# A change to a kernel

A Trainium2 kernel in raw Bass. Each change is traced through the code before it is run; then its result is given, and at the end why.

## The inputs

From the reference program:

~~~python
D_MODEL = 1024
BATCH = 1
SEQ = 256
DEPTH = 1
DEC_BATCH = 8
DEC_SEQ = 1
PAST_LEN = 2048
PAGE_SIZE = 128
A_HEADS = 8
HEAD_DIM = 64
A_WIDTH = A_HEADS * HEAD_DIM
PATTERNS = ((128, 1), (512, 4), (2048, 16))
MAX_WINDOW = 2048
BLOCK = 128
NUM_BUCKETS = 32
MAX_DISTANCE = 2048
SCALE = HEAD_DIM ** -0.5
NEG = -1e30
R_HEADS = 8
R_HEAD = 64
R_WIDTH = R_HEADS * R_HEAD
DECAY_LORA = 64
AAA_LORA = 64
GATE_LORA = 128
GN_EPS = 64e-5
N_RWKV_COLS = 3 * R_WIDTH + DECAY_LORA + AAA_LORA + GATE_LORA
N_IN_COLS = 3 * A_WIDTH + N_RWKV_COLS + 2 * D_MODEL
N_EXPERTS = 32
TOP_K = 4
D_EXPERT = D_MODEL
SWIGLU_LIMIT = 7.0
SWIGLU_ALPHA = 1.702
MOE_BLOCK = 128
RMS_EPS = 1e-6
kernel_name = 'dilated_rwkv7_moe_hybrid_step'
_drawn_inputs = setup_inputs
def setup_inputs(seed: int = 0) -> dict:
    key = jax.random.key(seed)
    ks = iter(jax.random.split(key, 40))
    nrm = lambda shape, scale: jax.random.normal(next(ks), shape, jnp.float32) * scale
    wbuf = min(MAX_WINDOW, PAST_LEN)
    L = DEPTH
    return {
        'x_prompt': nrm((BATCH, SEQ, D_MODEL), 1.0),
        'x_sample': nrm((DEC_BATCH, DEC_SEQ, D_MODEL), 1.0),
        'cache_k': nrm((L, DEC_BATCH, wbuf, A_HEADS, HEAD_DIM), 1.0),
        'cache_v': nrm((L, DEC_BATCH, wbuf, A_HEADS, HEAD_DIM), 1.0),
        'state_wkv': nrm((L, DEC_BATCH, R_HEADS, R_HEAD, R_HEAD), 0.3),
        'state_shift': nrm((L, DEC_BATCH, N_RWKV_COLS), 1.0),
        'rel_bias': nrm((NUM_BUCKETS, A_HEADS), 0.3),
        'ln1': 1.0 + nrm((L, D_MODEL), 0.01),
        'w_in': nrm((L, D_MODEL, N_IN_COLS), D_MODEL ** -0.5),
        'rwkv_mu': jax.random.uniform(next(ks), (L, N_RWKV_COLS), jnp.float32),
        'w0': jax.random.uniform(next(ks), (L, R_WIDTH), jnp.float32, -4.0, 1.0),
        'w_decay_up': nrm((L, DECAY_LORA, R_WIDTH), 0.5 * DECAY_LORA ** -0.5),
        'a0': nrm((L, R_WIDTH), 0.1),
        'w_a_up': nrm((L, AAA_LORA, R_WIDTH), AAA_LORA ** -0.5),
        'w_g_up': nrm((L, GATE_LORA, R_WIDTH), GATE_LORA ** -0.5),
        'k_k': 0.85 + nrm((L, R_WIDTH), 0.05),
        'k_a': 1.0 + nrm((L, R_WIDTH), 0.05),
        'r_k': nrm((L, R_HEADS, R_HEAD), 0.1),
        'gn_w': 1.0 + nrm((L, R_WIDTH), 0.01),
        'gn_b': nrm((L, R_WIDTH), 0.01),
        'w_branch_a': nrm((L, A_WIDTH, D_MODEL), A_WIDTH ** -0.5),
        'w_branch_b': nrm((L, R_WIDTH, D_MODEL), R_WIDTH ** -0.5),
        'w_out': nrm((L, D_MODEL, D_MODEL), D_MODEL ** -0.5),
        'ln2': 1.0 + nrm((L, D_MODEL), 0.01),
        'w_router': nrm((L, D_MODEL, N_EXPERTS), D_MODEL ** -0.5),
        'b_router': nrm((L, N_EXPERTS), 0.01),
        'w_gate_up': nrm((L, N_EXPERTS, D_MODEL, 2 * D_EXPERT), D_MODEL ** -0.5),
        'b_gate_up': nrm((L, N_EXPERTS, 2 * D_EXPERT), 0.01),
        'w_down': nrm((L, N_EXPERTS, D_EXPERT, D_MODEL), D_EXPERT ** -0.5),
        'b_down': nrm((L, N_EXPERTS, D_MODEL), 0.01),
        'ln_f': 1.0 + nrm((D_MODEL,), 0.01),
    }
def setup_inputs(seed=0):
    import zlib
    import numpy as np
    out = dict(_drawn_inputs(seed))
    spreads = {}
    factors = {'ln1': 2.77,
     'gn_w': 21.521,
     'gn_b': 36.812,
     'b_gate_up': 23.156,
     'b_down': 64.0,
     'ln_f': 166.049,
     'ln2': 4.089,
     'b_router': 4.273}
    for name, (base, spread) in spreads.items():
        noise = np.random.default_rng([zlib.crc32(name.encode()), seed]).standard_normal(out[name].shape)
        drawn = base * np.exp(spread * noise) if base else spread * noise
        out[name] = __import__('jax').numpy.asarray(drawn.astype(out[name].dtype))
    for name, factor in factors.items():
        out[name] = (out[name] * factor).astype(out[name].dtype)
    return out
~~~

## The kernel

This version passes the check below. Parts that the changes do not touch are left out, as marked.

~~~python
import concourse.bass as bass
from concourse import mybir
from contextlib import ExitStack
import numpy as np
F32 = mybir.dt.float32
I32 = mybir.dt.int32
ALU = mybir.AluOpType
ACT = mybir.ActivationFunctionType
AX = mybir.AxisListType
D = 1024
S = 256
NB = 8
T = S + NB
ROWS = [128, 128, NB]
NM = len(ROWS)
KD = D // 128
H = 8
# ... lines 18 to 24 left out
NE = 32
FE = 1024
SLOT = 64
OWN = NB
FREE = SLOT - OWN
PASSES = -(-S // FREE)
# ... lines 31 to 38 left out
P_LN1, P_MU, P_W0, P_A0, P_KK, P_KA, P_RK, P_GW, P_GB, P_N = 0, 8, 22, 26, 30, 34, 38, 42, 46, 50
CONSTS = (("ident", 128), ("ones", 128), ("slots", 128), ("idstack", 64), ("quad", 72), ("head_sum", 128), ("head_mean", 128),
          ("lo8", 128), ("up8", 128), ("up16", 128), ("up32", 128), ("strict", 128), ("incl", 128), ("neg_incl", 128), ("before", 128))
# ... lines 42 to 47 stand in the diff
    same = lambda n: p // n == c // n
    m = {
        "ident": p == c, "ones": p >= 0 * c, "head_sum": same(64), "head_mean": same(64) / 64.0,
        "lo8": same(8) & (c < p), "up8": same(8) & (p < c), "up16": same(16) & ~same(8) & (p < c),
        "up32": same(32) & ~same(16) & (p < c), "strict": same(32) & (p < c), "incl": same(32) & (p <= c),
        "neg_incl": -1.0 * (same(32) & (p <= c)), "before": p < c, "slots": 0 * p + np.where(c % SLOT < OWN, -0.5, c % SLOT - OWN + 1),
# ... lines 54 to 64 left out
    def count(d):
# ... lines 66 to 69 left out
    for dist, rows in ((dist_p, H), (dist_s, NB * H)):
# ... lines 71 to 76 left out
def psum_jobs():
    jobs = ["ln1T"] + [f"hT{m}{g}" for m in range(NM) for g in range(2)]
    pr = lambda first, last: [f"pr{n}" for n in range(first, last + 1)]
# ... lines 80 to 89 left out
    for k in ("A8", "Aub", "Auk", "A2", "A2T", "Brk", "X1T", "A4", "Brb", "X", "XT", "LX", "X2", "X2T", "LX2", "AV", "MT"):
        jobs += [f"{k}{par}" for par in range(2)]
        if k == "A2T":
            jobs += pr(41, 41)
    jobs += [f"HG{par}{m}" for par in range(2) for m in range(2)]
    jobs += [f"{k}{r}" for k in ("Y0", "Rp") for r in range(2)]
    jobs += STATE_JOBS
# ... lines 97 to 105 stand in the diff
MORDER = (2, 0, 1)
GROUPS = range(7)
GC = 6
def build(nc, A, O):
    jobs = psum_jobs()
# ... lines 111 to 118 stand in the diff
        def sem(name):
            return ctx.enter_context(nc.semaphore(name))
        RING = sb("ring", 24576)
        WORK = sb("work", 28600)
        PS = [ctx.enter_context(nc.psum_tensor(f"ps{b}", [128, 512], F32)) for b in range(8)]
        def view(base, off, *dims):
            n = int(np.prod(dims))
            v = base[:, off:off + n]
            if len(dims) > 1:
                names = "abcd"[:len(dims)]
                v = v.rearrange("p (" + " ".join(names) + ") -> p " + " ".join(names),
                                **{k: d for k, d in zip(names[1:], dims[1:])})
            return v
# ... lines 132 to 137 left out
        C = {n: view(WORK, at, w) for (n, w), at in zip(CONSTS, starts)}
# ... lines 139 to 188 left out
        mixT = view(WORK, 17576, KD, T)
# ... lines 190 to 220 left out
        natB = view(RING, 20480 + 3072, 2, 512)
        aA, aAT, aL1T, aL2T, aAuk, aBrk, aBrb, aA2, aA2T, aI, aIm = arr
        AV = aL1T
        HG = view(RING, 1024 * 10, 2, 2, 4, 128)
        TT = view(RING, 0, NCH, 4, 64)
        Zc = view(RING, 1024 * 4, NCH, 4, 64)
        stc = [view(RING, 1024 * 8 + 256 * i, 4, 64) for i in range(NCH)]
# ... lines 228 to 234 stand in the diff
        UNIT = [view(RING, 4096 * 5, 4096), view(RING, 4096 * 2, 4096), view(RING, 4096 * 3, 4096), view(WORK, KEPT, 4096),
                view(WORK, 13256, 4096), view(RING, 4096 * 4, 4096), view(WORK, 24504, 4096), view(RING, 0, 4096),
                view(RING, 4096, 4096), view(WORK, 4616, 4096)]
        acc = view(WORK, 4616, NM, D)
# ... lines 239 to 246 left out
        eps2, sq2, rs2, lss2, most, thr, marks = [kept(n) for n in (1, 3, 3, 1, 1, PASSES, PASSES)]
# ... lines 248 to 250 left out
        h2 = view(WORK, 10184, NM, D)
        h2T = view(WORK, 17576, KD, T)
        ln2b = view(WORK, 20448, D)
# ... lines 254 to 267 left out
        sqh = place(2, 2)
# ... lines 269 to 283 left out
        XG = place(2, 4, 2, SLOT)
        actT = place(4, 128)
        yS = place(512)
        selg = place(2, 128)
        lgT = sg[:, 0:264]
        place = places(12232, 13256)
        selgT_e = [place(256), selgT]
        selg_e = [selg, place(2, 128)]
# ... lines 292 to 295 left out
        full = [sem(f"bank{b}_full") for b in range(8)]
        evac = [sem(f"bank{b}_evacuated") for b in range(8)]
        SEM = {}
        def S_(name):
            if name not in SEM:
                SEM[name] = sem(name)
            return SEM[name]
        def take(eng, job):
            eng.wait_ge(full[bank[job]], turn[job])
        def after(eng, *names):
            for job in names:
                eng.wait_ge(evac[bank[job]], turn[job])
        def psum(job, *dims, parts=128):
            return view(PS[bank[job]], 0, *dims)[:parts]
        class Chain:
# ... lines 311 to 316 left out
            def free(self, ins, job):
                ins.then_inc(evac[bank[job]], 1)
                self.eng.wait_ge(evac[bank[job]], turn[job])
            def ready(self, ins, name, n=1):
                ins.then_inc(S_(name), 1)
                self.eng.wait_ge(S_(name), n)
# ... lines 323 to 328 left out
        def _(sp):
            def load(dst, src, name):
                sp.dma_start(dst, src).then_inc(S_(name), 16)
            def wait_pe(job):
                sp.wait_ge(full[bank[job]], turn[job])
# ... lines 334 to 339 left out
            def load_win(i, part=""):
                c0, n = {"": (0, 768), "a": (0, 384), "b": (384, 384), "but last": (0, 640)}[part]
                src = A["w_in"][0, :, GROUPS[i] * 768 + c0:GROUPS[i] * 768 + c0 + n].rearrange("(k p) n -> p k n", p=128)
# ... lines 343 to 361 left out
            def load_cached(dst, src, b, name):
                for t, n, first, step in cuts:
                    rows = src[0, b, first:first + step * (n - 1) + 1:step].rearrange("s h d -> s (h d)")
# ... lines 365 to 374 left out
            sp.wait_ge(S_("pool_early"), 1)
# ... lines 376 to 379 left out
            sp.wait_ge(S_("st_qn"), 16)
# ... lines 381 to 393 left out
            for m in range(2):
                sp.dma_start(O["pk"][0, 0, m * 128:(m + 1) * 128].rearrange("s h d -> s (h d)"), kn[:, m, :]).then_inc(S_("st_out"), 16)
            sp.dma_start(O["sk"][0, :, 0].rearrange("b h d -> b (h d)"), kn[:NB, 2, :]).then_inc(S_("st_out"), 16)
            for b in range(4, NB):
                sp.wait_ge(S_("s_red"), b - 3)
# ... lines 399 to 401 left out
            for m in range(2):
                sp.dma_start(O["pv"][0, 0, m * 128:(m + 1) * 128].rearrange("s h d -> s (h d)"), vn[:, m, :]).then_inc(S_("st_out"), 16)
            sp.dma_start(O["sv"][0, :, 0].rearrange("b h d -> b (h d)"), vn[:NB, 2, :]).then_inc(S_("st_out"), 16)
            wait_pe("pr17")
            load_win(4)
            for v in range(4):
                sp.wait_ge(S_("s_red"), v + 5)
# ... lines 409 to 420 left out
            load(last_win, A["w_in"][0, :, 41 * 128:42 * 128].rearrange("(k p) n -> p k n", p=128), "ld_win_1")
            wait_pe("s7")
            sp.wait_ge(S_("st_sv"), 16)
            for vh in range(2):
                for b in range(NB):
# ... lines 426 to 436 stand in the diff
                        if n == 3:
# ... lines 438 to 461 stand in the diff
                for g in range(2):
                    sp.wait_ge(S_("y"), 2 * m + g + 1)
                    sp.dma_start(O["yp"][0, m * 128:(m + 1) * 128, g * 512:(g + 1) * 512], acc[:, m, g * 512:(g + 1) * 512]).then_inc(S_("st_y"), 16)
            sp.wait_ge(S_("st_y"), 16 * 4)
        @block.scalar
        def _(act):
            A_ = Chain(act, "act_step")
            def evacuate(job, dst, src, func=ACT.Copy, **kw):
                take(act, job)
                A_.free(nc.scalar.activation(dst, src, func, **kw), job)
# ... lines 472 to 480 left out
            for m in range(NM):
# ... lines 482 to 484 left out
                for c in range(4):
                    ins = nc.scalar.activation(hT[:, 4 + c, m * 128:m * 128 + n], psum(job, 4, n)[:, c], ACT.Copy,
                                               scale=parT[:, P_LN1 + 4 + c:P_LN1 + 5 + c])
# ... lines 488 to 611 left out
            A_(nc.scalar.activation(lss[:1], eps[:1], ACT.Sqrt))
            evacuate("wkv", wkvn[:64], psum("wkv", 4, 128, parts=64))
            for c in range(4):
                after(act, f"mu{c}")
                A_.ready(nc.scalar.activation(e4w[:, c, :], YT[:, c, :], ACT.Square), "y_sq", c + 1)
            for c in range(4):
# ... lines 618 to 651 stand in the diff
                m = MORDER[i]
                n = ROWS[m]
                act.wait_ge(S_("sel_r"), i + 1)
                A_.ready(nc.scalar.activation(rexp[:n, m, :], lgt[:n, m, 0:NE], ACT.Exp, bias=ngm[:n, m:m + 1]), "r_exp", i + 1)
            route_exp(0)
            route_exp(1)
            evacuate("lo1", lgT[:, 128 + NB:256 + NB], psum("lo1", 128))
            act.wait_ge(S_("gate_s_full"), 1)
# ... lines 660 to 669 stand in the diff
                    A_(nc.scalar.activation(XG[:, h_, :, e_, 0:OWN], h2T[:, 4 * h_:4 * h_ + 4, S:T], ACT.Copy))
            gathered(0, 1, BX)
            act.wait_ge(S_("gateT_full"), 1)
            A_(nc.scalar.activation(selgT[0:NE], PS[BX][0:NE, 0:256], ACT.Copy))
            nc.scalar.activation(selgT[64:64 + NE], PS[BX][0:NE, 0:256], ACT.Copy).then_inc(S_("selgT_out"), 1)
            act.wait_ge(S_("npass"), 1)
            nc.scalar.activation(lss2[:1], lss2[:1], ACT.Copy).then_inc(S_("y_out"), 1)
            passes = act.value_load(npass[0:1, 0:1], min_val=1, max_val=PASSES)
            def sigmoid(it):
                act.wait_ge(S_("gt"), it + 1)
                nc.scalar.activation(sg, gt, ACT.Sigmoid, scale=ALPHA).then_inc(S_("sg"), 1)
            def act_transposed(it):
                act.wait_ge(S_("actT_full"), it + 1)
                nc.scalar.activation(actT, PS[BX][:, :].rearrange("p (c s) -> p c s", c=4), ACT.Copy).then_inc(S_("actT_out"), 1)
            def expert_rows(it, used):
                act.wait_ge(S_("samp_out"), it + 1)
                act.wait_ge(S_("unit_used"), used)
                nc.scalar.activation(yS, PS[BY][:, :], ACT.Copy).then_inc(S_("y_out"), 1)
            def table(func, count):
                nc.scalar.activation(lss2[:1], eps2[:1], func).then_inc(S_("table"), 1)
                act.wait_ge(S_("table"), count)
# ... lines 691 to 704 stand in the diff
                    table(ACT.Sqrt, pr * 2 + 2)
                    expert_rows(pr * 2 + 1, pr * 12 + 22)
            for m in range(2):
# ... lines 708 to 715 stand in the diff
                    A_.ready(nc.scalar.activation(rss, PS[BX][:, 0:1], ACT.Sqrt, bias=eps2, scale=1.0 / D), "samp_rms", 1)
            for g in (1, 0):
                act.wait_ge(S_("y_samp"), 2 - g)
                if g:
                    act.wait_ge(S_("samp_rs"), 1)
                    A_(nc.scalar.activation(accs[64:64 + NB], accs[64:64 + NB], ACT.Copy, scale=rss[64:64 + NB]))
# ... lines 722 to 724 left out
        def _(pool):
            G_ = Chain(pool, "pool_step")
            pool.wait_ge(full[bank["hT21"]], turn["hT21"])
# ... lines 728 to 734 left out
            for a in range(8):
                pool.dma_start(B3[a * 16:a * 16 + 16, :, 128:384],
                               bass.AP(bvec_d.tensor, 127 + a * (NREL - 16), [[NREL - 1, 16], [BROWS * NREL, H], [1, 256]])).then_inc(S_("bias_rows"), 16)
# ... lines 738 to 750 left out
            pool.wait_ge(full[bank["s7"]], turn["s7"])
# ... lines 752 to 781 left out
            def load(dst, src, name):
                pool.dma_start(dst, src).then_inc(S_(name), 16)
# ... lines 784 to 792 left out
            pool.wait_ge(S_("mix"), KD)
# ... lines 794 to 801 left out
            pool.wait_ge(full[bank["ht21"]], turn["ht21"])
# ... lines 803 to 806 left out
            rows = [slice(g * 64, g * 64 + NB) for g in range(2)]
# ... lines 808 to 812 left out
        def _(dve):
# ... lines 814 to 848 left out
            def reduce_b(b):
                dve.wait_ge(S_("pool_prod"), b + 1)
                src = Kb[b % 4].rearrange("p t (h d) -> p t h d", h=H)
# ... lines 852 to 914 left out
            src, dst = scanX, scanY
            for i, reach in enumerate((1, 2, 4, 8, 16)):
                ins = tt(dst[:, :, CH:2 * CH], src[:, :, CH:2 * CH], src[:, :, CH - reach:2 * CH - reach], ALU.add)
                V.ready(ins, "scan_done", 1) if i == 4 else V(ins)
                src, dst = dst, src
# ... lines 920 to 969 left out
            rows = lambda t, pr: t[:, pr].rearrange("p m h t -> p (m h) t")
# ... lines 971 to 1075 left out
            def residual(m, halves=(0, 1)):
                n = ROWS[m]
                a = lambda g: acc[:n, m, g * 512:(g + 1) * 512]
                x = lambda g: h2[:n, m, g * 512:(g + 1) * 512]
                if m == 2:
                    take(dve, "wo2")
                    for j in range(4):
                        ins = tt(a(j % 2), PS[bank["wo2"]][32 * j:32 * j + n, :], x(j % 2) if j < 2 else a(j % 2), ALU.add)
                        V.free(ins, "wo2") if j == 3 else V(ins)
                else:
                    for g in halves:
                        take(dve, f"wo{m}{g}")
                        V.free(tt(a(g), psum(f"wo{m}{g}", 512, parts=n), x(g), ALU.add), f"wo{m}{g}")
            def norm2(i):
                m = MORDER[i]
# ... lines 1091 to 1100 stand in the diff
            def route(i):
                m = MORDER[i]
                n = ROWS[m]
                take(dve, f"ro{m}")
                V.free(tt(lgt[:n, m, 0:NE], psum(f"ro{m}", NE, parts=n), brow_r[:n], ALU.add), f"ro{m}")
                V(v.max(max8[:n, m, :], lgt[:n, m, :]))
                V(v.match_replace(rep[:n, m, :], max8[:n, m, :], lgt[:n, m, :], NEG))
# ... lines 1108 to 1122 stand in the diff
                n = ROWS[m]
                dve.wait_ge(S_("r_exp"), i + 1)
                V(tt(gate[:n, m, :], rexp[:n, m, :], selr[:n, m, :], ALU.mult))
# ... lines 1126 to 1133 stand in the diff
            V.free(v.tensor_copy(h2T[:, 4:KD, 128:256], psum("ht11", 4, 128)), "ht11")
            gates(0)
            route(2)
            dve.wait_ge(S_("gate_s_full"), 1)
            dve.wait_ge(S_("gate_s_out"), 2)
            for q in (0, 64):
                V(v.tensor_copy(gsamp[q:q + NB, 0:NE], PS[BX][q:q + NB, 64:64 + NE]))
            take(dve, "rk")
            for m in range(2):
                V(v.scalar_tensor_tensor(posx[:, m, 0:NE], psum("rk", 3, NE)[:, m, :], 1.0, selr[:, m, :], ALU.add, ALU.mult))
            V.ready(tt(sel, bc(C["slots"].rearrange("p (e s) -> p e s", e=2), 1, 2), bc(posx[:, :, 0:2], 3, SLOT), ALU.is_equal), "sel", 1)
            V.free(v.tensor_reduce(most, psum("rk", 3, NE)[:, 2, :], AX.X, ALU.max), "rk")
# ... lines 1146 to 1157 left out
            def activate(it, used):
                dve.wait_ge(S_("unit_used"), used)
                v.tensor_scalar(gt, PS[BG][:, :], LIMIT, None, ALU.min).then_inc(S_("gt"), 1)
                v.tensor_scalar(up, PS[BU][:, :], LIMIT, -LIMIT, ALU.min, ALU.max).then_inc(S_("up"), 1)
                dve.wait_ge(S_("gt"), it + 1)
                dve.wait_ge(S_("up"), it + 1)
                v.scalar_tensor_tensor(up, up, 1.0, gt, ALU.add, ALU.mult).then_inc(S_("upgt"), 1)
# ... lines 1165 to 1170 left out
            def sample_rows(it):
                dve.wait_ge(S_("y_out"), it + 2)
                dve.wait_ge(S_("samp_out"), it + 1)
                v.scalar_tensor_tensor(accs, yS, gsamp[:, bass.ds(it, 1)], accs, ALU.mult, ALU.add).then_inc(S_("samp_out"), 1)
            with dve.Fori(0, passes) as p:
                with dve.Fori(0, NE // 2) as pair:
# ... lines 1177 to 1183 stand in the diff
                    pick_bias(1, ex0 + 1)
                    for e_ in range(2):
                        for m in range(2):
                            v.tensor_scalar(selg_e[e_][:, m, :], C["slots"], posx[:, m, bass.ds(it0 + e_, 1)],
                                            gate[:, m, bass.ds(ex0 + e_, 1)], ALU.is_equal, ALU.mult).then_inc(S_("selg"), 1)
                    activate(it0, pr * 12 + 14)
                    pick_bias(0, ex0 + 2)
                    it1 = dve.snap(it0 + 1)
                    activate(it1, pr * 12 + 18)
                    sample_rows(it0)
                    sample_rows(it1)
            last = dve.snap(passes * NE)
            dve.wait_ge(S_("samp_out"), last + 1)
# ... lines 1197 to 1204 stand in the diff
                 .then_inc(S_("y"), 1)
            dve.wait_ge(S_("ld_lnf"), 16)
            sum_squares(0)
            dve.wait_ge(S_("rms3"), 1)
            V(v.reciprocal(rs2[:, 0:1], rs2[:, 0:1]))
# ... lines 1210 to 1219 left out
        def _(pe):
            mm = nc.tensor.matmul
            def give(job):
                if turn[job] > 1:
                    pe.wait_ge(evac[bank[job]], turn[job] - 1)
            def done(ins, job):
                ins.then_inc(full[bank[job]], 1)
            def transposes(job, pieces, width, parts=128):
                give(job)
                for n, src in enumerate(pieces):
                    rows = src.shape[0]
                    last = nc.tensor.transpose(PS[bank[job]][:parts, n * width:n * width + rows], src, C["ident"][:rows, :rows])
# ... lines 1232 to 1367 left out
            pe.wait_ge(S_("rk"), 1)
# ... lines 1369 to 1378 left out
            half = lambda r: slice(r * 64, r * 64 + 64)
# ... lines 1380 to 1504 left out
            def late_piece(d, first):
                def between(h):
                    if h % 2 and h // 2 + first < 4:
                        branch("ma", d, wa, oaT, [h // 2 + first])
# ... lines 1509 to 1530 left out
            pe.sem_inc(S_("unit_used"), 2)
# ... lines 1532 to 1538 left out
            for c in range(4):
                pe.wait_ge(S_("obT"), c + 1)
                if c == 2:
                    after(pe, "ma7")
                    pe.sem_inc(S_("unit_used"), 1)
                if c == 3:
                    pe.sem_inc(S_("unit_used"), 2)
                for d in range(KD):
                    if c == 0:
                        give(f"mb{d}")
# ... lines 1549 to 1572 stand in the diff
                    rows = slice(32 * (k % 4), 32 * (k % 4) + NE)
                    last = mm(PS[bank[job]][rows, at:at + n], wr[:, k, :], h2T[:, k, token:token + n], start=k < 4, stop=k >= 4)
                return last
            def gate_scores(m, at):
                n = ROWS[m]
                give(f"ro{m}")
                done(mm(psum(f"ro{m}", NE, parts=n), lgT[:, at:at + n], C["quad"][:, 32:32 + NE], start=True, stop=True), f"ro{m}")
            def bank_free(b):
                pe.wait_ge(evac[b], max(turn[j] for j in jobs if bank[j] == b))
            def open_sum(m, g):
                bank_free(BA[m][g])
                return mm(PS[BA[m][g]][:, :], C["ident"], acc[:, m, g * 512:(g + 1) * 512], start=True, stop=False)
# ... lines 1585 to 1616 stand in the diff
            logits("lo1", 0, 128, 128, range(0, 4))
            open_sum(0, 1)
            after(pe, "ht11")
            done(logits("lo1", 0, 128, 128, range(4, KD)), "lo1")
            give("rk")
            rk = psum("rk", 3, NE)
# ... lines 1623 to 1629 left out
            bank_free(BX)
            nc.tensor.transpose(PS[BX][0:NE, 0:NB], gate[:NB, 2, :], C["ident"][:NB, :NB])
            for g in range(2):
                last = mm(PS[BX][g * 64:g * 64 + 64, 64:64 + NE], C["idstack"][0:NB, 0:64], gate[:NB, 2, :], start=True, stop=True)
            last.then_inc(S_("gate_s_full"), 1)
            pe.wait_ge(S_("samp_x"), 2)
            open_sum(1, 1).then_inc(S_("unit_used"), 1)
# ... lines 1637 to 1644 stand in the diff
                last.then_inc(S_("xg_full"), 1)
            def bias(count, pick, ebias):
                pe.wait_ge(S_("pick"), count)
                for i, g in ((0, 0), (1, 1), (0, 1), (1, 0)):
                    q = slice((2 * i + g) * NE, (2 * i + g + 1) * NE)
                    mm(PS[(BG, BU)[i]][g * 64:g * 64 + 64, :], pick[q, :], ebias[q, :], start=True, stop=False)
# ... lines 1651 to 1665 left out
            pe.wait_ge(S_("xgT_out"), 1)
            pe.wait_ge(S_("gate"), 3)
            for m in range(2):
                last = nc.tensor.transpose(PS[BX][0:NE, m * 128:(m + 1) * 128], gate[:, m, :], C["ident"])
            last.then_inc(S_("gateT_full"), 1)
            pe.sem_inc(S_("actT_out"), 1)
            def combine(selgT_ready, y_ready, selgT):
                pe.wait_ge(S_("selgT_out"), selgT_ready)
                pe.wait_ge(S_("y_out"), y_ready)
                for m in range(2):
# ... lines 1676 to 1698 stand in the diff
                            last = mm(PS[bnk][g * 64:g * 64 + 64, :], lhs,
# ... lines 1700 to 1705 stand in the diff
                    last = nc.tensor.transpose(PS[BX][:, c * 128:(c + 1) * 128], up[:, c:512:4], C["ident"])
                last.then_inc(S_("actT_full"), 1)
            def down(i, e_, landed, ks=range(KD)):
# ... lines 1709 to 1715 stand in the diff
                        last = mm(PS[BY][g * 64:g * 64 + 64, :], lhs, UNIT[n % HOMES][:, w0:w0 + 512], start=k == 0, stop=k == KD - 1)
                    if k % 4 == 3:
                        last.then_inc(S_("unit_used"), 1)
# ... lines 1719 to 1728 stand in the diff
                gate_up(i, 1, pr, landed)
                pe.wait_ge(S_("selgT_out"), pr + 2)
                down(i, 0, landed, range(0, 4))
# ... lines 1732 to 1744 stand in the diff
            pe.wait_ge(S_("selgT_out"), pe.snap(passes * (NE // 2)) + 1)
            pe.wait_ge(S_("y_out"), end + 1)
            for m in range(2):
                for g in range(2):
                    q = slice(g * 64, g * 64 + 64)
                    mm(PS[BA[m][g]][:, :], selgT[q, m * 128:(m + 1) * 128], yS[q, :], start=False, stop=True)\
# ... lines 1751 to 1761 left out
def kernel(**inputs):
# ... lines 1763 to 1767 left out
    A = {n[3:]: nc.dram_tensor(n, a.shape, mybir.dt.from_np(a.dtype), kind="ExternalInput").ap() for n, a in arrays.items()}
# ... lines 1769 to 1772 left out
~~~

## The check

Each version is built for the chip and then run in the instruction-level simulator with its race detector on. The run must end, and the outputs must be finite and agree with the reference within bounds. A version can fail by a data race, a semaphore race, a deadlock, NaN or inf, wrong values, a read of memory that it has not written, or a refusal by the build. The simulator fills memory that was never written with NaN and refuses most reads of bytes that still belong to an earlier tile.

## Change 1, to the kernel above

~~~diff
--- before.py
+++ after.py
@@ -42,6 +42,7 @@
 KEPT = 520
 EARLY = 1672
 HOMES = 10
+SPLIT = (10, 11, 12)
 def shape_constants():
     p = np.arange(128)[:, None]
     c = np.arange(128)[None, :]
@@ -97,9 +98,9 @@
     jobs += ["wkv", "sy"]
     jobs += [f"mu{c}" for c in range(4)] + [f"va{c}" for c in range(4)] + [f"ma{d}" for d in LATE_BRANCH]
     jobs += [f"mb{d}" for d in range(KD)]
-    jobs += ["wo00", "wo2", "wo01", "ht20", "ht21", "wo10", "ht00", "ht01", "wo11", "lo0", "ro2", "ro0", "ht10", "ht11", "lo1", "ro1"]
-    jobs += ["rk"]
     return jobs
+LAST_JOBS = (("wo00", 0), ("wo10", 1), ("wo2", 2), ("wo01", 3), ("ht20", 4), ("ht21", 5), ("los", 6), ("ro2", 7), ("wo11", 0), ("ht00", 4),
+             ("ht01", 5), ("lo0", 6), ("ro0", 7), ("ht10", 0), ("ht11", 4), ("lo1", 6), ("ro1", 7), ("rk", 5))
 STATE_JOBS = ["ma0", "TZ0", "TZ1", "TZ2", "TZ3", "ma1", "st1", "yt1", "st2", "yt2", "ma2", "st3", "yt3", "ma3",
               "TZ4", "TZ5", "TZ6", "TZ7", "yt4", "st4", "st5", "yt7", "yt5", "st6", "yt6", "st7"]
 LATE_BRANCH = range(4, 8)
@@ -111,8 +112,13 @@
     assert len(set(jobs)) == len(jobs)
     bank = {j: n % 8 for n, j in enumerate(jobs)}
     turn = {j: n // 8 + 1 for n, j in enumerate(jobs)}
+    first_last = len(jobs)
+    for j, b in LAST_JOBS:
+        bank[j] = (first_last + b) % 8
+        turn[j] = 1 + sum(bank[other] == bank[j] for other in jobs)
+        jobs.append(j)
     BG, BU, BY, BX = [bank[j] for j in ("lo1", "ro1", "rk", "ht10")]
-    BA = ((bank["ro2"], bank["ro0"]), (bank["lo0"], bank["ht11"]))
+    BA = ((bank["wo2"], bank["wo01"]), (bank["wo10"], bank["ht11"]))
     with ExitStack() as ctx:
         def sb(name, n, dt=F32, parts=128):
             return ctx.enter_context(nc.sbuf_tensor(name, [parts, n], dt))
@@ -228,7 +234,7 @@
         wkvn = view(WORK, 20744, 4, 128)
         wa = view(RING, 12288, 4, D)
         wb = view(RING, 16384, 4, D)
-        wo = view(RING, 0, KD, D)
+        wo = [view(RING, 4096 * g, KD, 512) for g in range(2)]
         YT = view(WORK, 20744 + 6176, 4, T)
         e4w = view(WORK, 20744 + 4096, 4, T)
         dtmp = view(WORK, 20744 + 1024, NCH, 4, 64)
@@ -426,11 +432,12 @@
                     p0 = vh * 64 + b * H
                     load(svec[p0:p0 + H], sv_d[b].rearrange("x (h d) -> h x d", h=H), "ld_svec")
             after(sp, "st7")
-            load(wo, A["w_out"][0].rearrange("(k p) n -> p k n", p=128), "ld_wo")
+            for g in range(2):
+                load(wo[g], A["w_out"][0, :, g * 512:(g + 1) * 512].rearrange("(k p) n -> p k n", p=128), "ld_wo")
             sp.wait_ge(S_("ld_ysn"), 16)
             wgu = A["w_gate_up"][0]
             wdn = A["w_down"][0]
-            def load_pairs(count, first, used, least=1):
+            def load_pairs(count, first, used, halves, least=1):
                 for i in range(count):
                     for x in range(12):
                         n = 12 * i + x
@@ -438,24 +445,29 @@
                             sp.wait_ge(S_("ld_acc"), 48)
                             sp.wait_ge(S_("ld_ln2"), 16)
                             sp.wait_ge(S_("ld_router"), 48)
+                        j, u = 2 * i + (x // 4 if x < 8 else (x - 8) // 2), (x % 4 if x < 8 else x % 2)
+                        rows, per = (wgu, 2) if x < 8 else (wdn, 4)
+                        src = rows[bass.ds(first + j, 1), u * per * 128:(u + 1) * per * 128, :]
+                        if n in SPLIT:
+                            parts = src.rearrange("a (p h j) n -> p h (a j n)", h=2, j=per // 2)
+                            sp.wait_ge(S_("half_used"), halves + SPLIT.index(n) + 1)
+                            sp.dma_start(UNIT[n % HOMES][:, 0:2048], parts[:, 0]).then_inc(S_(f"ld_u{n % HOMES}"), 16)
+                            sp.wait_ge(S_("unit_used"), used + n + 1)
+                            sp.dma_start(UNIT[n % HOMES][:, 2048:4096], parts[:, 1]).then_inc(S_(f"ld_u{n % HOMES}"), 16)
+                            continue
                         sp.wait_ge(S_("unit_used"), used + max(n + 1, least))
-                        if x < 8:
-                            j, u = 2 * i + x // 4, x % 4
-                            src = wgu[bass.ds(first + j, 1), u * 256:(u + 1) * 256, :].rearrange("a (p j) n -> p (a j n)", j=2)
-                        else:
-                            j, u = 2 * i + (x - 8) // 2, x % 2
-                            src = wdn[bass.ds(first + j, 1), u * 512:(u + 1) * 512, :].rearrange("a (p j) n -> p (a j n)", j=4)
+                        src = src.rearrange("a (p j) n -> p (a j n)", j=per)
                         sp.dma_start(UNIT[n % HOMES], src).then_inc(S_(f"ld_u{n % HOMES}"), 16)
             with sp.Fori(0, 3) as t:
-                load_pairs(5, sp.snap(t * 10), sp.snap(t * 60))
-            load_pairs(1, 30, 180)
+                load_pairs(5, sp.snap(t * 10), sp.snap(t * 60), sp.snap(t * 3))
+            load_pairs(1, 30, 180, 9)
             sp.wait_ge(S_("npass"), 1)
             passes = sp.value_load(npass[0:1, 0:1], min_val=1, max_val=PASSES)
             with sp.If(passes > 1):
                 with sp.Fori(1, passes) as p:
                     with sp.Fori(0, 3) as t:
-                        load_pairs(5, sp.snap(t * 10), sp.snap(p * (6 * NE) + t * 60), HOMES)
-                    load_pairs(1, 30, sp.snap(p * (6 * NE) + 180))
+                        load_pairs(5, sp.snap(t * 10), sp.snap(p * (6 * NE) + t * 60), sp.snap(p * 12 + t * 3), HOMES)
+                    load_pairs(1, 30, sp.snap(p * (6 * NE) + 180), sp.snap(p * 12 + 9))
             sp.wait_ge(S_("unit_used"), sp.snap(passes * (6 * NE) + (HOMES + 183 - 6 * NE)))
             load(lnfb, A["ln_f"].unsqueeze(0).broadcast_to([128, D]), "ld_lnf")
             for m in range(2):
@@ -618,34 +630,38 @@
                 evacuate(f"va{c}", e4w[:, c, :], psum(f"va{c}", T), ACT.Sqrt, bias=gn_eps)
             act.dma_start(O["pwkv"][0, 0].rearrange("(c a) v k -> v c a k", a=2),
                           wkvn[:64].rearrange("p c (a k) -> p c a k", a=2)).then_inc(S_("st_out"), 16)
+            def first_square(m):
+                after(act, f"wo{m}0")
+                A_.ready(nc.scalar.activation(h2[:, m, 0:512], acc[:, m, 0:512], ACT.Square, accum_out=sqh[:, m, 0:1]), "sq_half", m + 1)
             def rms2(i):
                 m = MORDER[i]
                 n = ROWS[m]
-                if m == 1:
-                    after(act, "wo10")
-                    A_.ready(nc.scalar.activation(h2[:, m, 0:512], acc[:, m, 0:512], ACT.Square, accum_out=sqh[:, 0, 0:1]), "sq_first", 1)
-                    after(act, "wo11")
+                if m != 2:
+                    after(act, f"wo{m}1")
                     A_(nc.scalar.activation(h2[:, m, 512:D], acc[:, m, 512:D], ACT.Square, accum_out=sq2[:, m:m + 1]))
-                    act.wait_ge(S_("ms_first"), 1)
-                    A_.ready(nc.scalar.activation(rs2[:, m:m + 1], sq2[:, m:m + 1], ACT.Sqrt, bias=sqh[:, 0, 1:2], scale=1.0 / D), "rms2", i + 1)
+                    act.wait_ge(S_("sq_sum"), m + 1)
+                    A_.ready(nc.scalar.activation(rs2[:, m:m + 1], sq2[:, m:m + 1], ACT.Sqrt, bias=sqh[:, m, 1:2], scale=1.0 / D), "rms2", i + 1)
                     return
-                after(act, "wo2" if m == 2 else "wo01")
+                after(act, "wo2")
                 A_(nc.scalar.activation(h2[:n, m, :], acc[:n, m, :], ACT.Square, accum_out=sq2[:n, m:m + 1]))
                 A_.ready(nc.scalar.activation(rs2[:n, m:m + 1], sq2[:n, m:m + 1], ACT.Sqrt, bias=eps2[:n], scale=1.0 / D), "rms2", i + 1)
             def h2_T(m):
                 for g in range(2 if m != 1 else 1):
                     evacuate(f"ht{m}{g}", h2T[:, 4 * g:4 * g + 4, m * 128:m * 128 + ROWS[m]], psum(f"ht{m}{g}", 4, ROWS[m]))
             act.wait_ge(S_("st_out"), 16 * 7)
+            first_square(0)
+            first_square(1)
             rms2(0)
             act.wait_ge(S_("moe_zero"), 1)
             act.wait_ge(S_("h2"), 1)
             for g in range(2):
                 A_.ready(nc.scalar.activation(accs[g * 64:g * 64 + NB], acc[:NB, 2, g * 512:(g + 1) * 512], ACT.Copy), "samp_x", g + 1)
+            h2_T(2)
             rms2(1)
-            h2_T(2)
+            evacuate("los", lgT[:, 128:128 + NB], psum("los", NB))
             h2_T(0)
-            evacuate("lo0", lgT[:, 0:128 + NB], psum("lo0", 128 + NB))
             rms2(2)
+            evacuate("lo0", lgT[:, 0:128], psum("lo0", 128))
             A_(nc.scalar.activation(lss2[:1], eps2[:1], ACT.Exp))
             h2_T(1)
             def route_exp(i):
@@ -660,10 +676,10 @@
             for g in range(2):
                 nc.scalar.activation(gsT[g * 64:g * 64 + NE], PS[BX][0:NE, 0:NB], ACT.Copy).then_inc(S_("gate_s_out"), 1)
             route_exp(2)
-            def gathered(half, count, b):
+            def gathered(half, count, b, c=slice(0, 4)):
                 act.wait_ge(S_("xg_full"), count)
-                nc.scalar.activation(XG[:, half, :, :, OWN:SLOT],
-                                     PS[b][:, :].rearrange("p (c e s) -> p c e s", c=4, e=2)[:, :, :, OWN:SLOT], ACT.Copy)\
+                nc.scalar.activation(XG[:, half, c, :, OWN:SLOT],
+                                     PS[b][:, :].rearrange("p (c e s) -> p c e s", c=4, e=2)[:, c, :, OWN:SLOT], ACT.Copy)\
                   .then_inc(S_("xgT_out"), 1)
             for h_ in range(2):
                 for e_ in range(2):
@@ -691,14 +707,15 @@
             with act.Fori(0, passes) as p:
                 with act.Fori(0, NE // 2) as pair:
                     pr = act.snap(p * (NE // 2) + pair)
-                    gathered(1, pr * 2 + 2, BY)
+                    gathered(1, pr * 3 + 2, BY, slice(0, 2))
+                    gathered(1, pr * 3 + 3, BY, slice(2, 4))
                     table(ACT.Sigmoid, pr * 2 + 1)
                     sigmoid(pr * 2)
+                    act_transposed(pr * 2)
                     act.wait_ge(S_("selgT_full"), pr + 1)
                     nc.scalar.activation(selgT_e[0], PS[BY][:, 0:256], ACT.Copy)
                     nc.scalar.activation(selgT_e[1], PS[BY][:, 256:512], ACT.Copy).then_inc(S_("selgT_out"), 1)
-                    act_transposed(pr * 2)
-                    gathered(0, pr * 2 + 3, BX)
+                    gathered(0, pr * 3 + 4, BX)
                     sigmoid(pr * 2 + 1)
                     expert_rows(pr * 2, pr * 12 + 20)
                     act_transposed(pr * 2 + 1)
@@ -708,8 +725,8 @@
                 for g in range(2):
                     act.wait_ge(S_("cmb_full"), 2 * m + g + 1)
                     A_.ready(nc.scalar.activation(h2[:, m, g * 512:(g + 1) * 512], PS[BA[m][g]][:, :], ACT.Square,
-                                                  accum_out=sqh[:, m, 0:1] if g == 0 else sq2[:, m:m + 1]), "sq_half", 2 * m + g + 1)
-                act.wait_ge(S_("sq_sum"), m + 1)
+                                                  accum_out=sqh[:, m, 0:1] if g == 0 else sq2[:, m:m + 1]), "sq_half", 2 * m + g + 3)
+                act.wait_ge(S_("sq_sum"), m + 3)
                 A_.ready(nc.scalar.activation(rs2[:, m:m + 1], sq2[:, m:m + 1], ACT.Sqrt, bias=sqh[:, m, 1:2], scale=1.0 / D), "rms3", m + 1)
                 if m == 0:
                     act.wait_ge(S_("samp_ms"), 1)
@@ -1091,10 +1108,10 @@
                 n = ROWS[m]
                 dve.wait_ge(S_("rms2"), i + 1)
                 V(v.reciprocal(rs2[:n, m:m + 1], rs2[:n, m:m + 1]))
-                if m == 1:
+                if m != 2:
                     for g in range(2):
                         q = slice(g * 512, (g + 1) * 512)
-                        V.ready(v.scalar_tensor_tensor(h2[:, m, q], acc[:, m, q], rs2[:, m:m + 1], ln2b[:, q], ALU.mult, ALU.mult), "h2", i + 1 + g)
+                        V.ready(v.scalar_tensor_tensor(h2[:, m, q], acc[:, m, q], rs2[:, m:m + 1], ln2b[:, q], ALU.mult, ALU.mult), "h2", 2 * i + g)
                     return
                 V.ready(v.scalar_tensor_tensor(h2[:n, m, :], acc[:n, m, :], rs2[:n, m:m + 1], ln2b[:n], ALU.mult, ALU.mult),
                         "h2", i + 1)
@@ -1108,15 +1125,20 @@
                 V(v.tensor_scalar(ngm[:n, m:m + 1], max8[:n, m, 4:5], -1.0, None, ALU.mult))
                 V.ready(v.tensor_scalar(selr[:n, m, :], rep[:n, m, 0:NE], NEG, None, ALU.is_equal), "sel_r", i + 1)
             dve.wait_ge(S_("ld_acc"), 48)
+            def first_mean(m):
+                dve.wait_ge(S_("sq_half"), m + 1)
+                V.ready(v.tensor_scalar(sqh[:, m, 1:2], sqh[:, m, 0:1], 1.0 / D, 1e-6, ALU.mult, ALU.add), "sq_sum", m + 1)
             residual(0, (0,))
+            residual(1, (0,))
+            first_mean(0)
+            first_mean(1)
             residual(2)
             dve.wait_ge(S_("ld_ln2"), 16)
             norm2(0)
             residual(0, (1,))
             norm2(1)
-            residual(1, (0,))
-            dve.wait_ge(S_("sq_first"), 1)
-            V.ready(v.tensor_scalar(sqh[:, 0, 1:2], sqh[:, 0, 0:1], 1.0 / D, 1e-6, ALU.mult, ALU.add), "ms_first", 1)
+            dve.wait_ge(S_("ld_router"), 48)
+            route(0)
             residual(1, (1,))
             def gates(i):
                 m = MORDER[i]
@@ -1126,8 +1148,6 @@
                 V(v.tensor_reduce(gsum[:n, m:m + 1], gate[:n, m, :], AX.X, ALU.add))
                 V(v.reciprocal(gsum[:n, m:m + 1], gsum[:n, m:m + 1]))
                 V.ready(v.tensor_scalar(gate[:n, m, :], gate[:n, m, :], gsum[:n, m:m + 1], None, ALU.mult), "gate", i + 1)
-            dve.wait_ge(S_("ld_router"), 48)
-            route(0)
             norm2(2)
             route(1)
             take(dve, "ht11")
@@ -1177,7 +1197,7 @@
                     pr = dve.snap(p * (NE // 2) + pair)
                     it0 = dve.snap(pr * 2)
                     ex0 = dve.snap(pair * 2)
-                    dve.wait_ge(S_("xg_full"), it0 + 2)
+                    dve.wait_ge(S_("xg_full"), pr * 3 + 3)
                     for n in range(4):
                         v.tensor_scalar(sel[:, n // 2, n % 2, :], C["slots"][:, 0:SLOT], posx[:, n // 2, bass.ds(it0 + 2 + n % 2, 1)], None,
                                         ALU.is_equal).then_inc(S_("sel_next"), 1)
@@ -1197,8 +1217,8 @@
             V(tt(gt, accs, accs, ALU.mult))
             V.ready(v.tensor_reduce(sqs, gt, AX.X, ALU.add), "samp_sq", 1)
             def sum_squares(m):
-                dve.wait_ge(S_("sq_half"), 2 * m + 1)
-                V.ready(v.tensor_scalar(sqh[:, m, 1:2], sqh[:, m, 0:1], 1.0 / D, 1e-6, ALU.mult, ALU.add), "sq_sum", m + 1)
+                dve.wait_ge(S_("sq_half"), 2 * m + 3)
+                V.ready(v.tensor_scalar(sqh[:, m, 1:2], sqh[:, m, 0:1], 1.0 / D, 1e-6, ALU.mult, ALU.add), "sq_sum", m + 3)
             def norm3(m, g):
                 a = acc[:, m, g * 512:(g + 1) * 512]
                 v.scalar_tensor_tensor(a, PS[BA[m][g]][:, :], rs2[:, m:m + 1], lnfb[:, g * 512:(g + 1) * 512], ALU.mult, ALU.mult)\
@@ -1549,24 +1569,24 @@
                     last = mm(psum(f"mb{d}", T), wb[:, c, d * 128:(d + 1) * 128], YT[:, c, :], start=c == 0, stop=c == 3)
                     if c == 3:
                         done(last, f"mb{d}")
-            pe.wait_ge(S_("ld_wo"), 16)
-            def out_projection(m, g, between=None):
+            pe.wait_ge(S_("ld_wo"), 32)
+            def out_projection(m, g, between={}):
                 job = f"wo{m}{g}"
                 give(job)
                 for k in range(KD):
-                    if between and k == 6:
-                        between()
+                    if k in between:
+                        between[k]()
                     if job == "wo00":
                         pe.wait_ge(S_("mix"), k + 1)
                     last = mm(psum(job, 512), mixT[:, k, m * 128:m * 128 + 128],
-                              wo[:, k, g * 512:(g + 1) * 512], start=k == 0, stop=k == KD - 1)
+                              wo[g][:, k, :], start=k == 0, stop=k == KD - 1)
                 done(last, job)
             def half(rows, u, j):
                 return rows[:, u * 256 + j:u * 256 + 256:2]
             def h2_T(i):
                 m = MORDER[i]
                 for g in range(2):
-                    pe.wait_ge(S_("h2"), i + 1 + (g if m == 1 else 0))
+                    pe.wait_ge(S_("h2"), 2 * i + g if i else 1)
                     transposes(f"ht{m}{g}", [half(h2[:ROWS[m], m, :], 2 * g + c // 2, c % 2) for c in range(4)], ROWS[m])
             def logits(job, at, n, token, ks=range(KD)):
                 for k in ks:
@@ -1585,32 +1605,38 @@
             out_projection(0, 0)
             after(pe, "mb7")
             pe.sem_inc(S_("unit_used"), 2)
+            out_projection(1, 0)
             give("wo2")
             for k in range(4):
                 for j in range(4):
                     kk, g = 2 * k + j // 2, j % 2
-                    last = mm(PS[bank["wo2"]][32 * j:32 * j + NB, :], mixT[:, kk, S:T], wo[:, kk, g * 512:(g + 1) * 512],
+                    last = mm(PS[bank["wo2"]][32 * j:32 * j + NB, :], mixT[:, kk, S:T], wo[g][:, kk, :],
                               start=k == 0, stop=k == 3)
             done(last, "wo2")
-            out_projection(0, 1)
+            def first_half_read():
+                after(pe, "wo2")
+                pe.sem_inc(S_("unit_used"), 1)
+            def sample_logits():
+                pe.wait_ge(S_("ld_router"), 48)
+                after(pe, "ht20", "ht21")
+                give("los")
+                done(logits("los", 0, NB, S), "los")
+            def sample_scores():
+                after(pe, "los")
+                gate_scores(2, 128)
+            out_projection(0, 1, {4: first_half_read})
             h2_T(0)
-            out_projection(1, 0)
-            h2_T(1)
-            def first_logits():
-                pe.wait_ge(S_("ld_router"), 48)
-                after(pe, "ht20", "ht21", "ht00", "ht01")
-                give("lo0")
-                logits("lo0", 128, NB, S)
-                done(logits("lo0", 0, 128, 0), "lo0")
-            out_projection(1, 1, first_logits)
-            after(pe, "lo0")
-            gate_scores(2, 128)
-            gate_scores(0, 0)
+            out_projection(1, 1, {2: sample_logits, 4: lambda: h2_T(1), 5: sample_scores})
+            after(pe, "ht00", "ht01")
+            give("lo0")
+            done(logits("lo0", 0, 128, 0), "lo0")
             after(pe, "wo10")
             open_sum(1, 0)
-            after(pe, "wo10", "wo11")
-            pe.sem_inc(S_("unit_used"), 2)
+            after(pe, "wo11")
+            pe.sem_inc(S_("unit_used"), 1)
             open_sum(0, 0)
+            after(pe, "lo0")
+            gate_scores(0, 0)
             h2_T(2)
             after(pe, "ht10")
             give("lo1")
@@ -1637,8 +1663,8 @@
             pe.wait_ge(S_("sel_r"), 3)
             mm(rk[:, 1, :], C["before"], selr[:, 1, :], start=False, stop=False)
             done(mm(rk[:, 2, :], C["ones"], selr[:, 1, :], start=False, stop=True), "rk")
-            def gather(half, b):
-                for c in range(4):
+            def gather(half, b, cs=range(4)):
+                for c in cs:
                     for m in range(2):
                         last = mm(PS[b][:, c * 128:(c + 1) * 128], h2[:, m, half * 512 + (c // 2) * 256 + c % 2:half * 512 + (c // 2 + 1) * 256:2],
                                   sel[:, m].rearrange("p e s -> p (e s)"), start=m == 0, stop=m == 1)
@@ -1676,23 +1702,34 @@
                     for g in range(2):
                         q = slice(g * 64, g * 64 + 64)
                         mm(PS[BA[m][g]][:, :], selgT[q, m * 128:(m + 1) * 128], yS[q, :], start=False, stop=False)
+            def unit_landed(n, landed):
+                home = n % HOMES
+                transfers = sum(2 if x % 60 in SPLIT else 1 for x in range(home, n + 1, HOMES))
+                pe.wait_ge(S_(f"ld_u{home}"), landed[min(home // 2, 1) + (home > 2)] + 16 * transfers)
             def gate_up(i, e_, pr, landed):
                 for k in range(KD):
                     if e_ and k == 2:
                         act_T(pr * 2 + 1)
                     if e_ and k == 4:
+                        pe.wait_ge(S_("selg"), pr * 4 + 4)
+                        for n in range(4):
+                            last = nc.tensor.transpose(PS[BY][:, n * 128:(n + 1) * 128], selg_e[n // 2][:, n % 2, :], C["ident"])
+                        last.then_inc(S_("selgT_full"), 1)
+                    if e_ and k == 6:
                         pe.wait_ge(S_("actT_out"), pr * 2 + 2)
                         pe.wait_ge(S_("sel_next"), pr * 4 + 4)
                         gather(0, BX)
                     if e_ == 0 and k == 2:
                         pe.wait_ge(S_("y_out"), pr * 2 + 1)
                         pe.wait_ge(S_("samp_out"), pr * 2 + 1)
-                        gather(1, BY)
-                    if e_ == 0 and k % 4 == 0:
-                        pe.wait_ge(S_("xgT_out"), pr * 2 + 1 + k // 4)
+                        gather(1, BY, (0, 1))
+                    if e_ == 0 and k in (0, 4, 6):
+                        pe.wait_ge(S_("xgT_out"), pr * 3 + (1, 2, 3)[max(0, k // 2 - 1)])
+                    if e_ == 0 and k == 4:
+                        gather(1, BY, (2, 3))
                     n, w0 = 12 * i + 4 * e_ + k // 2, (k % 2) * 2048
                     if k % 2 == 0:
-                        pe.wait_ge(S_(f"ld_u{n % HOMES}"), landed[n % HOMES >= 2] + 16 * (n // HOMES + 1))
+                        unit_landed(n, landed)
                     lhs = XG[:, k // 4, k % 4, e_, :]
                     for bnk, base in ((BG, 0), (BU, 1024)):
                         for g in range(2):
@@ -1700,6 +1737,8 @@
                                       UNIT[n % HOMES][:, w0 + base + g * 512:w0 + base + (g + 1) * 512], start=False, stop=k == KD - 1)
                     if k % 2:
                         last.then_inc(S_("unit_used"), 1)
+                    elif n % 60 < len(SPLIT):
+                        last.then_inc(S_("half_used"), 1)
             def act_T(count):
                 pe.wait_ge(S_("act"), count)
                 for c in range(4):
@@ -1709,7 +1748,7 @@
                 for k in ks:
                     n = 12 * i + 8 + 2 * e_ + k // 4
                     if k % 4 == 0:
-                        pe.wait_ge(S_(f"ld_u{n % HOMES}"), landed[n % HOMES >= 2] + 16 * (n // HOMES + 1))
+                        unit_landed(n, landed)
                     lhs = actT[:, k % 4, (k // 4) * 64:(k // 4) * 64 + 64]
                     for g in range(2):
                         w0 = (k % 4) * 1024 + g * 512
@@ -1719,10 +1758,6 @@
             def expert_pair(i, pr, landed):
                 gate_up(i, 0, pr, landed)
                 combine(pr + 1, pr * 2 + 1, selgT_e[1])
-                pe.wait_ge(S_("selg"), pr * 4 + 4)
-                for n in range(4):
-                    last = nc.tensor.transpose(PS[BY][:, n * 128:(n + 1) * 128], selg_e[n // 2][:, n % 2, :], C["ident"])
-                last.then_inc(S_("selgT_full"), 1)
                 pe.wait_ge(S_("up"), pr * 2 + 1)
                 pe.wait_ge(S_("ld_ebias"), 64)
                 bias(pr * 2 + 2, pick_e[1], ebias)
@@ -1732,13 +1767,13 @@
                 pe.wait_ge(S_("up"), pr * 2 + 2)
                 bias(pr * 2 + 3, pick_e[0], ebias)
                 down(i, 0, landed, range(4, KD))
-                pe.wait_ge(S_("xgT_out"), pr * 2 + 3)
+                pe.wait_ge(S_("xgT_out"), pr * 3 + 4)
                 act_T(pr * 2 + 2)
                 combine(pr + 2, pr * 2 + 2, selgT_e[0])
                 pe.wait_ge(S_("actT_out"), pr * 2 + 3)
                 down(i, 1, landed)
             with pe.Fori(0, passes) as p:
-                landed = [pe.snap(p * 320), pe.snap(p * 304)]
+                landed = [pe.snap(p * 384), pe.snap(p * 352), pe.snap(p * 304)]
                 for i in range(NE // 2):
                     expert_pair(i, pe.snap(p * (NE // 2) + i), landed)
             end = pe.snap(passes * NE)
~~~

### Trace

1. The diff in order.
   - `SPLIT = (10, 11, 12)` is added.
   - The tail jobs get explicit banks in `LAST_JOBS`, with a new job `los`. `BA` is defined from other jobs.
   - `wo` becomes two halves, with `ld_wo` at 32.
   - `load_pairs` splits three units per 60 and waits on `half_used`.
   - ACT gains `first_square`. `sq_half` and `sq_sum` shift, and `los` and `lo0` are evacuated apart.
   - `gathered` takes a chunk slice, giving three `xg_full`/`xgT_out` counts per pair.
   - DVE changes the `h2` counts, adds `first_mean`, and reorders `residual` and `route(0)`.
   - PE reorders the projections, moves the `selgT` transposes into `gate_up`, adds `unit_landed`, and has three `landed` values.

2. Banks, as offsets from `first_last`.
   - 0: wo00, wo11, ht10. 1: wo10. 2: wo2. 3: wo01. 4: ht20, ht00, ht11. 5: ht21, ht01, rk. 6: los, lo0, lo1. 7: ro2, ro0, ro1.
   - `turn[j] = 1 + sum(...)` counts earlier tenants before `jobs.append(j)`, and every bank's list matches PE issue order.
   - BG, BU, BY, BX are 6, 7, 5, 0. BA is 2, 3, 1, 4. All eight are distinct.

3. Can an open sum read `acc` too soon?
   - `open_sum(1, 0)` follows `after(pe, "wo10")`.
   - `open_sum(0, 0)` waits only for bank 2, that is wo2. It reads the wo00 result. DVE runs `residual(0, (0,))`, whose `free` waits on itself, before `residual(2)`, so wo2's evacuation implies it.
   - `open_sum(0, 1)` waits for wo01's bank. `open_sum(1, 1)` follows `after(pe, "wo11")` and the ht11 bank. Closed.

4. Credits of `unit_used` before the experts.
   - They are 2, 1, 2, 2, then `first_half_read` 1, wo11 1, and `open_sum(1, 1)` 1, which totals 10.
   - Credit 8 opens home 7, `view(RING, 0, 4096)`, which is `wo[0]`. Its readers are wo00, wo10 and wo2, all issued before the wait `after(pe, "wo2")`. The Trainium skill's page on TensorE says that matmuls complete in program order, so wo2's completion covers all three.
   - Credit 9 opens home 8, `wo[1]`, last read by wo11. Credit 10 opens home 9 over `acc`, after all four identity sums. No home opens early.

5. Does the alias `h2T`/`mixT` (both at 17576, same shape) break under the new order?
   - Columns 256:264 are written after wo2 was evacuated.
   - Columns 0:128 are written from ht00/ht01, which need `h2` at 2 and 3, hence wo01 finished.
   - Columns 128:256 are written from ht10/ht11, transposed after wo11 was issued. At that moment wo11 has no reads left.
   - Inside wo11, `sample_logits` reads only columns S:T, already written. Its groups use banks 4 to 7 while wo11 holds bank 0, so no `first_mm` clears another's bits.

6. Is `h2` overwritten while it still holds x? `first_square(0)` writes `h2[:, 0, 0:512]` after wo00's evacuation, the DVE add that read x there. `first_square(1)` does the same after wo10. `rms2` writes the second halves after `wo{m}1`. Closed.

7. Deadlock in the router phase?
   - DVE: residual 00, residual 10, `first_mean` (`sq_half` 1, 2), residual 2, norm2(0), residual 01, norm2(1), route(0), residual 11, norm2(2), route(1), ht11.
   - ACT: squares 0 and 1, rms2(0), samp_x, ht20/21, rms2(1), los, ht00/01, rms2(2), lo0, ht10.
   - PE: wo00, wo10, wo2, wo01, ht20/21, wo11 with {los, ht00/01, ro2} inside, lo0, ro0, ht10/11, lo1.
   - At k=4 of wo11, `h2` at 2 and 3 needs rms2(1), which needs wo01 and not wo11. At k=5, los needs ACT past rms2(1), which holds.
   - DVE's route(0) needs ro2, given inside wo11 before `done`, and PE does not need residual 11 there. rms2(2) needs wo11 and `sq_sum` 2, and lo0 follows. No cycle is visible. The issue of the router load is in left-out lines.

8. Counts. `h2` goes 1, then 2*1+0=2, 3, then 4, 5. PE waits 1, 2/3, 4/5. `sq_half` goes 1, 2, then 3 to 6, and `sum_squares` waits 3 and 5. `sq_sum` goes 1, 2, then 3, 4, and ACT waits `m + 3`. `sqh[:, m]` gives each row its own pair. All agree.

9. `los` fills all four quadrants (`32 * (k % 4)`, NE=32) in columns 0:8. Its evacuation writes `lgT[:, 128:136]`, and `gate_scores(2, 128)` reads exactly that. `lo0` fills `lgT[:, 0:128]`. No byte is unwritten.

10. Split loads.
    - n=10 waits `half_used` 1, incremented at n=0, k=0, whose matmuls read columns 0:2048. The second half waits `unit_used` 11, which is 10 credits plus unit 0.
    - n=11 and n=12 go likewise with units 1 and 2. Block t=1 waits from 3+1, matched by units 60 to 62. In the last block (units 180 to 191), n=10 and 11 wait 10 and 11. Each pass gives 4*3=12 increments, and `p * 12` matches.
    - The layout `(p h j)` with h=2 is row p*4+2h+j for down and p*2+h for gate, with columns h*2048 onward. This equals the whole-unit order.

11. Landing counts.
    - Homes 0 and 1 have 20 units plus 4 splits: 24*16=384. Home 2 has 19 plus 3: 352. The others have 19: 304.
    - The index `min(home // 2, 1) + (home > 2)` gives 0, 0, 1, 2, 2 and on.
    - Two halves share one semaphore in flight. The Trainium skill's page on DMA warns that completions then mix. PE waits for both: unit 10 needs 16*3, and no wait stands at 32. Unit 20 is not issued until unit 10 was used. The same applies to `ld_wo` at 32.

12. The pair loop, pr=0.
    - PE waits xgT 1, 2, 3 at k=0, 4, 6. `max(0, k // 2 - 1)` gives 0, 1, 2. Gathers raise `xg_full` to 2 (k=2), 3 (k=4) and 4 (second expert, k=6), and ACT waits 2, 3, 4. For pr=15 the values are 46 to 49.
    - Can the second gather collide with ACT's read of BY? It is issued after the `xgT_out` wait for the first two chunks. ACT's next read waits for the new `xg_full`. The gather's starts clear bits only, and finished columns keep their data.
    - XG chunks 2:4 of half 1 are written while PE reads chunks 0:2, which is disjoint. DVE rewrites `sel` only at `xg_full` 3pr+3, after both gathers.

13. Moved transposes. BY is free since xgT 3pr+3 was waited in the first expert. The combine reading `selgT_e[1]` is issued before. ACT now does `act_transposed` first, which matches PE k=2 before k=4. `gather(0, BX)` at k=6 waits actT_out 2pr+2, which that ACT step gives. `down` waits selgT_out pr+2 before writing BY. DVE rewrites `selg_e` only after the next pair's xg_full, behind these transposes. No cycle.

14. The riskiest access is the early half-unit DMA into a home still being read. It is closed by `last.then_inc(S_("half_used"), 1)` on the final matmul of that half. Next come the open sums, closed by the DVE order. What remains is in left-out lines: where `sqh`, `sg` and `lgt` lie, and when the router is loaded. No fault was found, so the forecast is a pass.

Verdict before the run: it passes the check (chance of passing: 84 in 100).

### Result

The version passed the check. It also gave the right result on a Trainium2 chip.

## Why change 1 passed

A near version failed with a semaphore race:

~~~text
SemaphoreRace: PE (I-5657) waits for semaphore $165 ld_half >= 16, which can be met by SP (I-306) (incremented it to 16) and also by SP (I-340) (incremented it to 48): on hardware the wait may pass after either.
~~~

From that version to this one:

~~~diff
--- before.py
+++ after.py
@@ -452,5 +452,5 @@
                             parts = src.rearrange("a (p h j) n -> p h (a j n)", h=2, j=per // 2)
                             sp.wait_ge(S_("half_used"), halves + SPLIT.index(n) + 1)
-                            sp.dma_start(UNIT[n % HOMES][:, 0:2048], parts[:, 0]).then_inc(S_("ld_half"), 16)
+                            sp.dma_start(UNIT[n % HOMES][:, 0:2048], parts[:, 0]).then_inc(S_(f"ld_u{n % HOMES}"), 16)
                             sp.wait_ge(S_("unit_used"), used + n + 1)
                             sp.dma_start(UNIT[n % HOMES][:, 2048:4096], parts[:, 1]).then_inc(S_(f"ld_u{n % HOMES}"), 16)
@@ -1704,7 +1704,7 @@
                         mm(PS[BA[m][g]][:, :], selgT[q, m * 128:(m + 1) * 128], yS[q, :], start=False, stop=False)
             def unit_landed(n, landed):
-                if n % 60 in SPLIT:
-                    pe.wait_ge(S_("ld_half"), landed[2] + 16 * (n // 60 * len(SPLIT) + SPLIT.index(n % 60) + 1))
-                pe.wait_ge(S_(f"ld_u{n % HOMES}"), landed[n % HOMES >= 2] + 16 * (n // HOMES + 1))
+                home = n % HOMES
+                transfers = sum(2 if x % 60 in SPLIT else 1 for x in range(home, n + 1, HOMES))
+                pe.wait_ge(S_(f"ld_u{home}"), landed[min(home // 2, 1) + (home > 2)] + 16 * transfers)
             def gate_up(i, e_, pr, landed):
                 for k in range(KD):
@@ -1774,5 +1774,5 @@
                 down(i, 1, landed)
             with pe.Fori(0, passes) as p:
-                landed = [pe.snap(p * 320), pe.snap(p * 304), pe.snap(p * 176)]
+                landed = [pe.snap(p * 384), pe.snap(p * 352), pe.snap(p * 304)]
                 for i in range(NE // 2):
                     expert_pair(i, pe.snap(p * (NE // 2) + i), landed)
~~~

The delicate place is counting the half-unit loads. The near version sent the first halves of units 10, 11 and 12 to one semaphore, `ld_half`. SP issues each after a `half_used` count of 1, 2 or 3, which PE gives while reading units 0, 1 and 2. PE first waits for unit 10 much later, in `down`, so all three transfers can be in flight. `ld_half >= 16` can then be met by another unit's transfer. The message names SP increments to 16 and to 48; the latter is likely unit 12's.

In this version both halves go to `S_(f"ld_u{n % HOMES}")`. Home 0 is waited at 16 for unit 0 and at 48 for unit 10, since `transfers` counts 1 + 2. Unit 10's first half is issued only after `half_used` 1, so behind PE's wait at 16. Unit 20 needs `unit_used` 21, so unit 10 has been used. No wait falls between the two halves, so their mixing does no harm.

The pass offsets agree: 24*16 = 384 for homes 0 and 1, 22*16 = 352 for home 2, 19*16 = 304 for the rest. The rule comes from the message. The Trainium skill's DMA page supports it: only the full count means landed, and DMAs in flight that share a semaphore fill each other's counts.

The trace in hindsight. The forecast was right. Step 11 decided it: it recounted 384, 352 and 304, and saw that on home 0 "no wait stands at 32" and that unit 20 waits for unit 10's use. Step 10 supplies the other half, the `half_used` gate. Recounted: ten credits, 12 `half_used` increments a pass, and eight distinct banks. Steps 7 and 14 left open the issue of the router load and the placement of `sqh`, `sg` and `lgt`, which stand in left-out lines; the simulator and chip runs met no fault there.

To carry over. When a load is split into parts issued early, check which transfers can be in flight on each semaphore, and that every wait on it counts all of them, except those ordered after the wait or after the increments that it counts. Then recount the per-pass offsets, home by home.
